# A change to a kernel

A Trainium2 kernel in raw Bass. Each change is traced through the code before it is run; then its result is given, and at the end why.

## The inputs

From the reference program:

~~~python
D_MODEL = 2048
BATCH = 1
SEQ = 256
DEPTH = 2
EPS = 1e-6
POOL_WINDOWS = (2, 4, 8, 16)
POOL_GROUPS = len(POOL_WINDOWS)
POOL_WIDTH = D_MODEL // 2
POOL_GC = POOL_WIDTH // POOL_GROUPS
DSA_HEADS = 16
DSA_HEAD_DIM = 64
DSA_WIDTH = DSA_HEADS * DSA_HEAD_DIM
IDX_HEADS = 16
IDX_DIM = 64
DSA_MAX_TOPK = 256
Q_BLOCK = 128
SWA_Q_HEADS = 32
SWA_KV_HEADS = 4
SWA_HEAD_DIM = 64
SWA_WIDTH = SWA_Q_HEADS * SWA_HEAD_DIM
WINDOW = 128
NUM_BUCKETS = 32
MAX_DISTANCE = 1024
BIAS_HEADS = 32
EVEN_SPLITS = (POOL_WIDTH, POOL_WIDTH,
               DSA_WIDTH, DSA_HEAD_DIM, DSA_HEAD_DIM,
               DSA_WIDTH,
               IDX_HEADS * IDX_DIM, IDX_DIM, IDX_HEADS)
EVEN_IN = sum(EVEN_SPLITS)
EVEN_OUT_IN = POOL_WIDTH + DSA_WIDTH
ODD_SPLITS = (SWA_WIDTH, SWA_KV_HEADS * SWA_HEAD_DIM, SWA_KV_HEADS * SWA_HEAD_DIM, SWA_WIDTH)
ODD_IN = sum(ODD_SPLITS)
DEPTH_2 = 1
N_HEADS = 8
HEAD_DIM = 128
ATTN_W = N_HEADS * HEAD_DIM
MOBA_BLOCK = 256
MOBA_TOPK = 3
LRU_CONV = 4
def setup_inputs(seed=0):
    out = dict(first_inputs(seed))
    for name, value in second_inputs(seed + 1).items():
        if name != "x":
            out[name + "_2"] = value
    return out
def setup_inputs(seed=0):
    import zlib
    import numpy as np
    out = dict(_drawn_inputs(seed))
    spreads = {}
    factors = {'even_norm': 2.721,
     'even_pool_scale': 5.976,
     'even_q_gain': 8.0,
     'even_k_gain': 8.0,
     'odd_norm': 8.0,
     'odd_q_gain': 8.0,
     'odd_k_gain': 8.0,
     'odd_sinks': 8.775,
     'norm_mix_g_2': 12.13,
     'gate_b_2': 30.915,
     'rel_table_2': 200.0,
     'lru_ba_2': 200.0,
     'lru_bx_2': 200.0,
     'norm_mlp_g_2': 110.139,
     'final_g_2': 21.78,
     'lru_conv_b_2': 64.0,
     'lru_lambda_2': 26.472,
     'w_attn_o_2': 7.786,
     'lru_conv_w_2': 8.0,
     'lru_wa_2': 8.0,
     'lru_wx_2': 8.0,
     'w_lru_o_2': 8.0}
    for name, (base, spread) in spreads.items():
        noise = np.random.default_rng([zlib.crc32(name.encode()), seed]).standard_normal(out[name].shape)
        drawn = base * np.exp(spread * noise) if base else spread * noise
        out[name] = jnp.asarray(drawn.astype(out[name].dtype))
    for name, factor in factors.items():
        out[name] = (out[name] * factor).astype(out[name].dtype)
    return out
~~~

## The kernel

This version passes the check below. Parts that the changes do not touch are left out, as marked.

~~~python
import math
from contextlib import ExitStack, contextmanager
import numpy as np
import concourse.bass as bass
from concourse import mybir
F32 = mybir.dt.float32
F32R = mybir.dt.float32r
ALU = mybir.AluOpType
ACT = mybir.ActivationFunctionType
AX_X = mybir.AxisListType.X
P = 128
T = 256
D = 2048
NT = D // P
HALF = NT // 2
UNIT = HALF * T
EPS = 1e-6
NEG = -1.0e30
SUB = 1024
# ... lines 20 to 36 left out
L1_INDEX, L1_QUERIES, L1_ATTEND, L1_POOL = 16, 32, 48, 80
L1_SILU = (58, 65)
L2_SILU = (25, 41, 56, 65)
L2_ORDER = ("q0", "q1", "g0", "q2", "g1", "q3", "g2", "g3")
L2_SUMS = (10, 20, 34, 52)
# ... lines 42 to 52 stand in the diff
for _name, _n in (("g_even", NT), ("g_odd", NT), ("g_mix", NT), ("g_mlp", NT),
                  ("pool_scale", HALF), ("dsa_q", 1), ("dsa_k", 1), ("swa_q", 1), ("swa_k", 1),
                  ("conv_w", 4 * HALF), ("conv_b", HALF), ("ba", HALF),
# ... lines 56 to 58 left out
class Count:
    def __init__(self, sem):
        self.sem, self.base, self.i, self.step = sem, 0, None, 0
    @property
    def value(self):
        return self.base if self.i is None else self.i * self.step + self.base
    def add(self, n=1):
        self.base += n
        return self.value
@contextmanager
def loop(eng, n, steps):
    starts = [c.base for c, _ in steps]
    with eng.Fori(0, n) as i:
        for c, step in steps:
            c.i, c.step = i, step
        yield i
    for (c, step), start in zip(steps, starts):
        assert c.base == start + step, (c.sem, c.base - start, step)
        c.base, c.i = start + n * step, None
class Attention:
# ... lines 79 to 99 left out
    def high_at(self, u):
        last = u == len(self.units) - 1
# ... lines 102 to 116 left out
def build(nc, x_in, w_in, small_in_dram, tables_in, onehot_in, const_in, final_in, gate_in, out):
    n_subs = w_in.shape[0]
# ... lines 119 to 125 left out
    def view(name, shape, offset, dt=F32):
        return nc.alloc_sbuf_tensor_at(name, shape, dt, offset=offset)
    with ExitStack() as ctx:
        def sem(name):
            return ctx.enter_context(nc.semaphore(name))
        X = fixed("X", [P, NT, T])
# ... lines 132 to 138 left out
        G2 = fixed("G2", [P, NT, 2, T], F32R)
        GH, GL = G2[:, :, 0, :], G2[:, :, 1, :]
        s_at = place[0]
        S = fixed("S", [P, 8 * HALF, T])
# ... lines 143 to 202 left out
        MIX = view("MIX", [P, 2, D], s_at)
        SG = view("SG", [P, 2, WIDE], s_at + 4 * 16 * T)
        YT = view("YT", [P, 2, WIDE], s_at + 4 * 20 * T)
        GATE_B = [view(f"GATE_B{k}", [P, D], s_at + 4 * t * T) for k, t in enumerate((24, 56, 32))]
        UT = S[:, 0:2, :]
        UU = S[:, 4:6, :]
        XT = view("XT", [P, 2, D], s_at + 4 * 32 * T)
        GAIN = view("GAIN", [P, D], s_at + 4 * 48 * T)
# ... lines 211 to 217 stand in the diff
                enumerate(((DSA, unit(6)), (SWA, unit(6)), (MOBA, unit(7))))}
        GP = ctx.enter_context(nc.psum_tensor("GP", [P, 2, 4, T], F32))
# ... lines 220 to 226 left out
        def halves_of(block):
            return GP[:, block % 2].rearrange("p (n h) t -> p n h t", h=2)
        raw_full = [sem(f"raw_full{k}") for k in range(AHEAD)]
        hi_ready, lo_ready, subs_used = sem("hi_ready"), sem("lo_ready"), sem("subs_used")
# ... lines 231 to 236 stand in the diff
        gh_ready, gl_ready = sem("gh_ready"), sem("gl_ready")
        sq_ready, ssq_done = sem("sq_ready"), sem("ssq_done")
        var_ready, std_ready = sem("var_ready"), sem("std_ready")
        gate_ready = sem("gate_ready")
        dve_step, pool_step, act_step = sem("dve_step"), sem("pool_step"), sem("act_step")
        consts_set = sem("consts_set")
        rows_done, rows_copied, rows_stored = sem("rows_done"), sem("rows_copied"), sem("rows_stored")
        bias_in = [sem("bias_in0"), sem("bias_in1")]
        idx_ready, idx_free, relu_used = sem("idx_ready"), sem("idx_free"), sem("relu_used")
        score_ready, score_causal = sem("score_ready"), sem("score_causal")
        log_ready, log_free = sem("log_ready"), sem("log_free")
# ... lines 248 to 256 stand in the diff
        silu1, silu2, kv_head_ready = sem("silu1"), sem("silu2"), sem("kv_head_ready")
        once = {n: sem(n) for n in (
# ... lines 259 to 266 left out
        def _(sp):
            for k in range(AHEAD):
                sp.dma_start(X[:, 4 * k:4 * k + 4, :], x_in[:, 4 * k:4 * k + 4, :]).then_inc(x_in_sem[k], 16)
                sp.dma_start(RAW[:, k, :], w_in[k]).then_inc(raw_full[k], 16)
            with sp.Fori(1, n_subs // AHEAD) as i:
# ... lines 272 to 283 stand in the diff
            pt_free = [None]
            def three(o, wh, wl, r2, start, stop):
# ... lines 286 to 288 left out
            def by_halves(o, w, r, start, stop):
                for m in range(2):
                    c = slice(HD * m, HD * m + HD)
                    mm = pe.matmul(o[c], w[:, c], r, start=start, stop=stop, skip_group_check=True)
                return mm
            def take_sub():
# ... lines 295 to 307 stand in the diff
                            pe.wait_ge(done, before + step * (j + 1))
                        pe.wait_ge(hi_ready, sub.value + i + 1)
                        wh = WH[:, (sub.base + i) % AHEAD].rearrange("p (k n) -> p k n", k=4)
                        for k in range(4):
                            if tiles is not None:
                                pe.wait_ge(hl_ready, tiles + 4 * j + k + 1)
                            for n in range(2):
# ... lines 315 to 320 stand in the diff
                            for n in range(2):
                                mm = pe.matmul(ps[:, n, 1, :], wl[:, k, n * P:(n + 1) * P],
                                               R2[:, k0 + 4 * j + k, 0, :], start=False,
# ... lines 324 to 331 stand in the diff
                    return pe.matmul(ps[:, h], R2[:, k0 + 2 * j + k, part, h * P:(h + 1) * P], w[:, k],
                                     start=start, stop=stop, skip_group_check=True)
# ... lines 334 to 342 left out
                for j in range(n - LAST_SUBS if last else n):
                    if first is not None:
                        pe.wait_ge(gl_ready, first + j)
                    pe.wait_ge(hi_ready, sub.value + 1)
                    for k in range(2):
                        if tiles is not None:
                            pe.wait_ge(hl_ready, tiles + 2 * j + k + 1)
# ... lines 350 to 355 left out
                    mm.then_inc(subs_used, 1)
# ... lines 357 to 359 left out
                if last:
                    for h in range(2):
                        for i in range(LAST_SUBS):
                            j, slot = n - LAST_SUBS + i, (sub.base + i) % AHEAD
                            pe.wait_ge(lo_ready, sub.value + i + 1)
# ... lines 365 to 367 left out
                            if h:
                                mm.then_inc(subs_used, 1)
                        if h == 0:
                            mm.then_inc(half_done, 1)
            def gemm_pair(R2, tiles, waits, tick):
# ... lines 373 to 457 left out
            def index(n):
                if n == 0:
                    pe.wait_ge(psum_free, 5)
                if n >= 2:
                    pe.wait_ge(idx_free, n)
                qt, even = [(qt, heads) for qt in (1, 0) for heads in index_banks(qt)][n]
                nk = P * (qt + 1)
                for m, h0 in enumerate(even):
                    for b in range(2):
                        h, r = h0 + b, slice(HD * b, HD * b + HD)
                        mm = pe.matmul(LOG[:, b, m * nk:(m + 1) * nk],
                                       S[r, h // 2, qt * P:(qt + 1) * P], IKT[r, 0:nk],
                                       start=True, stop=True, skip_group_check=True)
                        if m == len(even) - 1:
                            mm.then_inc(idx_ready, 1)
            def tick1(n):
# ... lines 474 to 503 left out
            for half in range(2):
                ps = GP[:, open_block() % 2]
# ... lines 506 to 525 left out
            def tick2(n):
                if n == 3:
                    transposes([KV2[:, 2 + b % 2, (b // 2) * P:(b // 2 + 1) * P] for b in range(4)],
                               (psum_free, L1_BLOCKS + 2), once["v2_transposed"], (once["v2_taken"], 1))
                if n == 4:
                    pe.wait_ge(once["ksq2"], 1)
                    pe.wait_ge(log_free, BEFORE[SWA][1])
                    for a in range(2):
                        r = slice(HD * a, HD * a + HD)
                        mm = pe.matmul(LOG[r, 0, :].rearrange("p (a t) -> p a t", a=2), ones[r, 0:HD],
                                       KSQ2[r, :, :], start=True, stop=True, skip_group_check=True)
                    mm.then_inc(once["ksq2_summed"], 1)
                if n in L2_START:
                    pe.wait_ge(kv_head_ready, L2_START.index(n) + 1)
                attend(SWA, n, half_rows(lambda h: h // 2),
                       lambda h, nk: K2[HD * (h % 2):HD * (h % 2) + HD, h // 8, 0:nk],
                       lambda h, kt: V2[:, kt, h // 16, HD * (h // 8 % 2):HD * (h // 8 % 2) + HD])
                if n in L2_SUMS:
                    j = L2_SUMS.index(n)
                    pe.wait_ge(q2_squared, j + 1)
                    pe.wait_ge(*pt_free[0])
                    for qt in range(2):
                        for t in range(4):
                            c = 8 * qt + 2 * t
                            mm = by_halves(PT[:, 0, c:c + 2], SQ2[:, t, qt * P:(qt + 1) * P], pair[:, :],
                                           start=True, stop=True)
                    mm.then_inc(q2_summed, 1)
                    pt_free[0] = (q2_taken, j + 1)
# ... lines 554 to 560 left out
            def tick3(n):
                if n == MOBA.at[0]:
                    pe.wait_ge(psum_free, L2_BLOCKS + 10)
                attend(MOBA, n, lambda h, qt: S[:, h, qt * P:(qt + 1) * P],
                       lambda h, nk: S[:, HALF + h, 0:nk], lambda h, kt: V3[:, kt, h, :])
            def lru_gates(half):
# ... lines 567 to 579 left out
                mm.then_inc(subs_used, 1)
                sub.add()
            for b in range(20):
                gemm(H2, tick=lambda j: tick3(4 * b + j))
                if 4 * b + 4 in (L3_GATES, L3_GATES + 8):
                    lru_gates((4 * b + 4 - L3_GATES) // 8)
            for B2, k0, ready in ((G2, 0, (gl_ready, 18)), (G2, HALF, (gl_ready, 19))):
                with loop(pe, 4, [(sub, 3 * AHEAD), (blk, 2)]):
                    by_token(H2)
                    pe.wait_ge(*ready)
# ... lines 590 to 601 stand in the diff
            gemm(H2, tiles=48)
            ssq(3)
# ... lines 604 to 618 left out
        def _(act):
            sub, blk = Count(hi_ready), Count(psum_free)
            raw = [Count(raw_full[k]) for k in range(AHEAD)]
            var, used = Count(var_ready), Count(subs_used)
            rounds = [(sub, 16), (blk, 4), (used, 16)] + [(c, 16 * 4) for c in raw]
            def splits(n, tick=None):
                for j in range(n):
                    slot = sub.base % AHEAD
                    act.wait_ge(raw_full[slot], raw[slot].add(16))
                    if sub.i is not None or sub.base >= AHEAD:
                        act.wait_ge(highs_used, sub.value - (AHEAD - 1))
                    act.activation(WH[:, slot], RAW[:, slot], ACT.Copy).then_inc(hi_ready, 1)
                    sub.add()
# ... lines 632 to 638 stand in the diff
                if blk.base:
                    act.wait_ge(psum_free, blk.value)
                blk.add()
                act.activation(LO[:, :, :], halves_of(blk.base - 1)[:, :, 1, :], ACT.Copy).then_inc(lo_taken, 1)
            def wide_splits(n, tick=None):
                splits(n, tick)
                used.add(n)
                blk.add()
            def root(src, dst):
                act.wait_ge(var_ready, var.add())
                act.activation(dst, src, ACT.Sqrt).then_inc(std_ready, 1)
            def token_root():
                root(TF[:, 0:T], TF[:, T:])
            def h_hi(gain, t0, n, ready):
                act.wait_ge(*ready)
                for k in range(n):
                    act.activation(HH[:, bass.ds(t0 + k, 1), :], X[:, bass.ds(t0 + k, 1), :], ACT.Copy,
                                   scale=small[:, bass.ds(t0 + (SMALL[gain] + k), 1)]).then_inc(hh_ready, 1)
# ... lines 657 to 674 left out
            def mix_hi(q, h):
                act.wait_ge(mix_turned, 2 * q + h + 1)
                act.activation(GH[:, 4 * q:4 * q + 4, h * P:(h + 1) * P], PT[:, :, :], ACT.Copy).then_inc(gh_ready, 1)
# ... lines 678 to 739 left out
            def tick1(n):
# ... lines 741 to 757 left out
                if n in L1_SILU:
                    half = L1_SILU.index(n)
                    act.wait_ge(psum_free, 15 + 2 * half)
                    g = S[:, 16 + 4 * half:20 + 4 * half, :]
                    act.activation(g, g, ACT.Silu).then_inc(silu1, 1)
                if n == L1_POOL - 5:
                    act.wait_ge(once["pooled"], 1)
                    act.activation(GH[:, 0:8, :], S[:, 0:8, :], ACT.Copy).then_inc(once["pooled_hi"], 1)
                if n in (L1_POOL - 8, L1_POOL):
                    half = n // L1_POOL
                    act.wait_ge(psum_free, L1_PROJ - 2 + 2 * half)
# ... lines 769 to 772 left out
            for half in range(2):
                wide_splits(1, lambda j: tick1(L1_POOL + half))
                act.wait_ge(psum_free, blk.value)
                act.activation(GH[:, 4 * half:4 * half + 4, :], S[:, 24 + 4 * half:28 + 4 * half, :], ACT.Copy)\
                   .then_inc(gh_ready, 1)
            paired_residual_blocks("g_odd", lambda j: tick1(L1_POOL + 2 + j))
            block_splits()
            token_root()
            block_splits()
            def tick2(n):
# ... lines 783 to 789 stand in the diff
                    act.wait_ge(psum_free, L1_BLOCKS + 4 + 2 * L2_ORDER.index(f"q{j}"))
                    if j:
                        act.wait_ge(q2_summed, j)
                    act.activation(SQ2[:, :, :], S[:, 4 * j:4 * j + 4, :], ACT.Square).then_inc(q2_squared, 1)
                attend(SWA, n)
                if n in L2_SILU:
                    act.wait_ge(psum_free, L1_BLOCKS + 2 + 2 * (n // 8))
                    j = int(L2_ORDER[n // 8 - 1][1])
                    g = S[:, 16 + 4 * j:20 + 4 * j, :]
                    act.activation(g, g, ACT.Silu).then_inc(silu2, 1)
                if n in L2_ROOT:
                    root(q_var[:, 0, :], q_var[:, 1, :])
# ... lines 802 to 818 left out
            def sc_hi(half):
                act.wait_ge(once[f"sc_ready{half}"], 1)
                t = slice(4 * half, 4 * half + 4)
                act.activation(SCH[:, t, :], S[:, 16 + 4 * half:20 + 4 * half, :], ACT.Copy)\
                   .then_inc(once[f"sc_hi{half}"], 1)
            def tick3(n):
                attend(MOBA, n)
                if n == L3_CONV + 16:
                    act.wait_ge(once["xc_ready"], 1)
                    act.activation(XCH[:, :, :], XC, ACT.Copy).then_inc(once["xc_hi"], 1)
                if n == L3_CONV + 17:
                    act.wait_ge(once["abs_lam"], 1)
                    act.activation(SP8[:, 1, :], SP8[:, 0, :], ACT.Exp, scale=-1.0).then_inc(once["exp_lam"], 1)
                if n == L3_GATES:
                    act.wait_ge(subs_used, lru_subs[0])
# ... lines 834 to 874 left out
            def gates():
                act.wait_ge(psum_free, blk.value)
                act.activation(SG[:, :, :], SG[:, :, :], ACT.Sigmoid).then_inc(gate_ready, 1)
# ... lines 878 to 887 left out
            def hidden_hi(t0):
                act.wait_ge(psum_free, blk.value)
                act.activation(GH[:, bass.ds(t0, 2), :], UT, ACT.Square)
                act.activation(UU, UT, ACT.Square).then_inc(gh_ready, 1)
            def take_turned(n):
                q, h = n // 2, n % 2
                act.wait_ge(xt_ready, n + 1)
                act.activation(XT[:, h, WIDE * q:WIDE * q + WIDE].rearrange("p (b t) -> p b t", b=4), PT[:, :, :],
                               ACT.Copy).then_inc(xt_taken, 1)
            def last_square(q, h):
                act.activation(SQ_OUT[:, 2 * q + h, :], XT[:, h, WIDE * q:WIDE * q + WIDE], ACT.Square,
                               accum_out=PART[:, h, q:q + 1]).then_inc(last_squares, 1)
            for g in range(4):
# ... lines 901 to 909 left out
                else:
                    with loop(act, 2, rounds) as i:
                        for b in range(4):
                            block_splits()
                            hidden_hi(8 * i + 2 * b)
                if g < 3:
                    with loop(act, 2, [(sub, 16), (blk, 2), (used, 16)] + [(c, 16 * 4) for c in raw]):
                        for _ in range(2):
# ... lines 918 to 932 stand in the diff
            hh, gh, gr, steps_n = Count(hh_ready), Count(gh_ready), Count(gate_ready), Count(dve_step)
            std, lo = Count(std_ready), Count(lo_taken)
            adds = [(sub, 16), (used, 16), (blk, 4), (steps_n, 4)]
            rounds = adds + [(lo, 4)]
            def splits(n, tick=None):
                for j in range(n):
                    slot = sub.base % AHEAD
                    dve.wait_ge(hi_ready, sub.value + 1)
                    if sub.i is not None or sub.base >= AHEAD:
                        dve.wait_ge(subs_used, sub.value - (AHEAD - 1))
                    dve.tensor_tensor(WL[:, slot], RAW[:, slot], WH[:, slot].bitcast(F32), ALU.subtract)\
                       .then_inc(lo_ready, 1)
# ... lines 945 to 950 stand in the diff
            def block_done(n):
                dve.wait_ge(subs_used, used.add(n))
                blk.add()
                return GP[:, (blk.base - 1) % 2]
            def whole(dst, n=4):
                used.add(n)
                dve.wait_ge(lo_taken, lo.add())
                blk.add()
                return dve.tensor_tensor(dst, halves_of(blk.base - 1)[:, :, 0, :], LO[:, :, :], ALU.add)
# ... lines 960 to 964 left out
            def variance(src, n, var, ready):
                dve.wait_ge(*ready)
                return dve.tensor_scalar(var, src, 1.0 / n, EPS, ALU.mult, ALU.add).then_inc(var_ready, 1)
            def rsqrt_of(var, tmp, y):
                dve.wait_ge(std_ready, std.add())
                step(dve.reciprocal(y, tmp))
                step(dve.tensor_tensor(tmp, y, y, ALU.mult))
                step(dve.tensor_tensor(tmp, tmp, var, ALU.mult))
                step(dve.tensor_scalar(tmp, tmp, -0.5, 1.5, ALU.mult, ALU.add))
                step(dve.tensor_tensor(y, y, tmp, ALU.mult))
# ... lines 975 to 987 left out
            def g_lo(dst, src, hi):
                dve.wait_ge(gh_ready, gh.add())
                dve.tensor_tensor(dst, src, hi.bitcast(F32), ALU.subtract).then_inc(gl_ready, 1)
            def add_wide_residual(t0, subs):
                ps = block_done(subs)
                for k in (0, 2):
                    s = slice(t0 + k, t0 + k + 2)
                    ins = dve.tensor_tensor(X[:, s, :], ps[:, k:k + 2], X[:, s, :], ALU.add)
                ins.then_inc(psum_free, 1)
            def add_residual(t0):
                block_done(4)
# ... lines 999 to 1020 stand in the diff
                splits(1)
                add_wide_residual(4, 2)
# ... lines 1023 to 1033 left out
            def mix_lo(q, h):
                c = slice(h * P, (h + 1) * P)
                g_lo(GL[:, 4 * q:4 * q + 4, c], PT[:, :, :], GH[:, 4 * q:4 * q + 4, c])
# ... lines 1037 to 1111 left out
                if k == 16:
                    splits(1)
# ... lines 1114 to 1125 stand in the diff
            ins.then_inc(psum_free, 1)
            def scores(n):
# ... lines 1128 to 1139 left out
                dve.sem_inc(relu_used, 1)
            def tick1(n):
# ... lines 1142 to 1161 left out
                if n == L1_INDEX + 14:
                    dve.sem_inc(score_ready, 1)
# ... lines 1164 to 1173 left out
                if n == L1_ATTEND:
                    step(dve.tensor_scalar(SCORE[:, :], SCORE[:, :], 0.5 * (TAKEN + FUTURE), NEG, ALU.is_gt,
                                           ALU.mult))
                    dve.sem_inc(once["dsa_operands"], 1)
                attend(DSA, n, lambda h, qt: rq[:, 16 * qt + h:16 * qt + h + 1], gate=silu1,
                       mask=lambda qt: SCORE[:, 0:T] if qt else SCORE[:, T:])
                if n == L1_POOL - 4:
                    dve.wait_ge(once["pooled_hi"], 1)
# ... lines 1182 to 1192 stand in the diff
                    t = 4 * half + k
# ... lines 1194 to 1199 stand in the diff
            splits(4)
            token_norm(1)
# ... lines 1202 to 1204 left out
            def tick2(n):
                if n == 3:
# ... lines 1207 to 1218 stand in the diff
                                                      scalar=gg[r, 1:2], in1=RK2[r, k // 2, :], op0=ALU.mult,
                                                      op1=ALU.mult))
                    dve.sem_inc(kv_head_ready, 1)
                if n in L2_VAR:
                    j = L2_VAR.index(n)
                    variance(PT[:, 0, 0:16], HD, q_var[:, 0, :], (q2_summed, j + 1))
                    dve.wait_ge(var_ready, std.base + 1)
                    dve.sem_inc(q2_taken, 1)
                attend(SWA, n, lambda h, qt: rq[:, 16 * (h // 8) + 8 * qt + h % 8:16 * (h // 8) + 8 * qt + h % 8 + 1],
                       gate=silu2)
                if n - 2 in L2_SUMS:
                    j = L2_SUMS.index(n - 2)
                    y = rq[:, 16 * j:16 * j + 16]
# ... lines 1232 to 1238 stand in the diff
            paired_residual_blocks("g_mix", lambda j: tick2(64 + j))
            splits(4)
            token_norm(2)
            diag = TF[:, 0:T].rearrange("p (h t) -> p h t", h=2)
            step(dve.tensor_tensor(diag, rs[:, :].rearrange("p (h t) -> p h t", h=2),
                                   ident[:, None, :].to_broadcast([P, 2, P]), ALU.mult))
            step(dve.tensor_reduce(rs_tok[:, :], diag, AX_X, ALU.add))
            splits(4)
            for q in range(2):
                if q:
                    splits(8)
                ps = block_done(8).rearrange("p (h n) t -> p h (n t)", h=2)
# ... lines 1251 to 1273 left out
            def sc_product(half):
                sb, conv = S[:, 16 + 4 * half:20 + 4 * half, :], S[:, 48 + 4 * half:52 + 4 * half, :]
                dve.wait_ge(psum_free, L3_BLOCKS - 2 + 2 * half)
                dve.tensor_tensor(sb, sb, conv, ALU.mult)\
                   .then_inc(once[f"sc_ready{half}"], 1)
            def sc_lo(half):
                dve.wait_ge(once[f"sc_hi{half}"], 1)
                t = slice(4 * half, 4 * half + 4)
                dve.tensor_tensor(SCL[:, t, :], S[:, 16 + 4 * half:20 + 4 * half, :], SCH[:, t, :].bitcast(F32),
                                  ALU.subtract).then_inc(once[f"sc_lo{half}"], 1)
# ... lines 1284 to 1300 left out
            def tick3(n):
# ... lines 1302 to 1339 left out
                    dve.tensor_tensor(S[:, 32:40, :], S[:, 32:40, :], S[:, 24:32, :], ALU.mult)\
                       .then_inc(once["lru_ready"], 1)
# ... lines 1342 to 1348 stand in the diff
                    used.add(1)
            sc_product(1)
            sc_lo(1)
            dve.wait_ge(once["sc_lo1"], 1)
            def mix_block(branch, q, tick=None):
                c = bass.ds(WIDE * q, WIDE)
                splits(8, tick)
                ps = block_done(8).rearrange("p (h n) t -> p h (n t)", h=2)
                for h in range(2):
                    ins = dve.scalar_tensor_tensor(out=SG[:, h, :], in0=ps[:, h], scalar=rs_tok[:, h:h + 1],
                                                   in1=GATE_B[branch][:, c], op0=ALU.mult, op1=ALU.add)
                ins.then_inc(psum_free, 1)
# ... lines 1361 to 1381 stand in the diff
                dve.scalar_tensor_tensor(out=UT, in0=UT, scalar=0.0, in1=rs_of(2), op0=ALU.max, op1=ALU.mult)\
                   .then_inc(psum_free, 1)
                g_lo(GL[:, bass.ds(t0, 2), :], UU, GH[:, bass.ds(t0, 2), :])
            for g in range(4):
# ... lines 1386 to 1397 left out
                if g == 0:
                    dve.wait_ge(xt_taken, 2 * ROUNDS)
                if g < 3:
                    with loop(dve, 2, [(sub, 16), (used, 16), (blk, 2)]) as i:
# ... lines 1402 to 1430 stand in the diff
            def step(ins):
                ins.then_inc(pool_step, 1)
                pool.wait_ge(pool_step, steps_n.add())
            def squares(n, ready, groups=4):
                if n:
                    pool.wait_ge(ssq_done, n)
                for j in range(groups):
                    pool.wait_ge(*ready(j))
# ... lines 1439 to 1445 left out
                pool.sem_inc(sq_ready, 1)
# ... lines 1447 to 1460 left out
            pool.sem_inc(consts_set, 1)
# ... lines 1462 to 1529 left out
def weight_stream(a):
# ... lines 1531 to 1534 left out
    subs = [keys.reshape(4, 4, P, 256).transpose(0, 2, 1, 3).reshape(4, P, SUB)]
# ... lines 1536 to 1546 left out
    xr, gr, sb, sc, sx = (blocks(w, r(3072 + 1024 * k, 1024)) for k in range(5))
# ... lines 1548 to 1558 left out
    return np.concatenate(subs, axis=0)
def tiles(v):
# ... lines 1561 to 1584 left out
    ins = [nc.dram_tensor(n, v.shape, F32, kind="ExternalInput").ap() for n, v in arrays.items()]
# ... lines 1586 to 1590 left out
~~~

## The check

Each version is built for the chip and then run in the instruction-level simulator with its race detector on. The run must end, and the outputs must be finite and agree with the reference within bounds. A version can fail by a data race, a semaphore race, a deadlock, NaN or inf, wrong values, a read of memory that it has not written, or a refusal by the build. The simulator fills memory that was never written with NaN and refuses most reads of bytes that still belong to an earlier tile.

## Change 1, to the kernel above

~~~diff
--- before.py
+++ after.py
@@ -42,11 +42,12 @@
 L2_VAR = (11, 21, 35, 52)
 L2_ROOT = (11, 21, 35, 53)
 L2_START = (13, 27, 41, 55)
+L2_KEYS, L2_HEADS = 8, (9, 10, 12, 13)
 L3_CONV, L3_GATES, L3_LRU, L3_SC = 28, 48, 59, 48
 L1_OUT_TILES = (8, 9, 10, 11, 0, 1, 2, 3, 4, 5, 6, 7, 12, 13, 14, 15)
 WIDE = 512
 ROUNDS = D // WIDE
-LAST_SUBS = 1
+LAST_SUBS = 4
 WARM = 24
 SMALL = {}
 N_SMALL = 0
@@ -211,7 +212,7 @@
         Y = view("Y", [P, 2, D], s_at + 4 * 16 * T)
         SQ_OUT = view("SQ_OUT", [P, 2 * ROUNDS, WIDE], h_at)
         PART = view("PART", [P, 2, ROUNDS], s_at + 4 * 12 * T)
-        LAST_RS = view("LAST_RS", [P, 4, 2], s_at + 4 * 13 * T)
+        LAST_RS = view("LAST_RS", [P, 2, 4], s_at + 4 * 13 * T)
         LBUF = {a: view(f"L{n}", [P, 2, 4, T], o) for n, (a, o) in
                 enumerate(((DSA, unit(7)), (SWA, unit(5)), (MOBA, gunit(2))))}
         BBUF = {a: view(f"B{n}", [P, 2, 4, T], o) for n, (a, o) in
@@ -231,6 +232,7 @@
         highs_used = sem("highs_used")
         psum_free, lo_taken = sem("psum_free"), sem("lo_taken")
         consts_in = sem("consts_in")
+        first_left = sem("first_left")
         gain_in, small_in, sq0_ready = sem("gain_in"), sem("small_in"), sem("sq0_ready")
         x_in_sem = [sem(f"x_in{k}") for k in range(4)]
         hh_ready, hl_ready = sem("hh_ready"), sem("hl_ready")
@@ -248,9 +250,9 @@
         max_ready, p_ready = sem("max_ready"), sem("p_ready")
         pt_ready, pt_taken, pv_done = sem("pt_ready"), sem("pt_taken"), sem("pv_done")
         o_ready, ot_ready, ot_taken, gated = sem("o_ready"), sem("ot_ready"), sem("ot_taken"), sem("gated")
-        out_ready, out_done, last_squares = [sem("out_ready0"), sem("out_ready1")], sem("out_done"), sem("last_squares")
+        out_ready, out_done, last_squares = sem("out_ready"), sem("out_done"), sem("last_squares")
         xt_ready, xt_taken, gain_last, last_rs = sem("xt_ready"), sem("xt_taken"), sem("gain_last"), sem("last_rs")
-        half_done, half_added = sem("half_done"), sem("half_added")
+        half_done, half_added, third_ready = sem("half_done"), sem("half_added"), sem("third_ready")
         mix_ready, mix_turned = sem("mix_ready"), sem("mix_turned")
         gate_b_in = [sem(f"gate_b_in{k}") for k in range(3)]
         q2_squared, q2_summed, q2_taken = sem("q2_squared"), sem("q2_summed"), sem("q2_taken")
@@ -272,12 +274,13 @@
                 for k in range(AHEAD):
                     sp.wait_ge(lo_ready, AHEAD * i + (k + 1 - AHEAD))
                     sp.dma_start(RAW[:, k, :], w_in[AHEAD * i + k]).then_inc(raw_full[k], 16)
-            for q in range(ROUNDS):
-                c = slice(WIDE * q, WIDE * q + WIDE)
-                for h in range(2):
-                    sp.wait_ge(out_ready[h], q + 1)
-                    sp.dma_start(out[:, h, c], Y[:, h, c]).then_inc(out_done, 16)
-            sp.wait_ge(out_done, 16 * 2 * ROUNDS)
+            for h in range(2):
+                sp.wait_ge(out_ready, 2 * h + 1)
+                sp.dma_start(out[:, h, 0:2 * WIDE], Y[:, h, 0:2 * WIDE]).then_inc(out_done, 16)
+                sp.wait_ge(third_ready, h + 1)
+                sp.wait_ge(out_ready, 2 * h + 2)
+                sp.dma_start(out[:, h, 2 * WIDE:], Y[:, h, 2 * WIDE:]).then_inc(out_done, 16)
+            sp.wait_ge(out_done, 16 * 4)
         @block.tensor
         def _(pe):
             sub, blk = Count(subs_used), Count(psum_free)
@@ -295,13 +298,15 @@
                 pe.wait_ge(lo_ready, sub.value + 1)
                 return sub.base % AHEAD
             def open_block():
-                if blk.base >= 2:
+                if blk.base == 2 and blk.i is None:
+                    pe.wait_ge(first_left, 1)
+                elif blk.base >= 2:
                     pe.wait_ge(psum_free, blk.value - 1)
                 blk.add()
                 return blk.base - 1
-            def gemm(R2, nkt=NT, k0=0, ready=None, tiles=None, tick=None):
+            def gemm(R2, nkt=NT, k0=0, ready=None, tiles=None, tick=None, after={}):
                 ps = halves_of(open_block())
-                for group in [(j,) for j in range(nkt // 4)] if tick or ready or tiles is not None else [range(nkt // 4)]:
+                for group in [(j,) for j in range(nkt // 4)] if ready or tiles is not None else [range(nkt // 4)]:
                     for i, j in enumerate(group):
                         if ready is not None:
                             done, before, step = ready
@@ -315,6 +320,8 @@
                                 mm = pe.matmul(ps[:, n], wh[:, k, n * P:(n + 1) * P], R2[:, k0 + 4 * j + k],
                                                start=(j == 0 and k == 0), stop=False, skip_group_check=True)
                         mm.then_inc(highs_used, 1)
+                        if tick and j % 2:
+                            tick(j // 2)
                     for j in group:
                         wl = WL[:, take_sub()].rearrange("p (k n) -> p k n", k=4)
                         for k in range(4):
@@ -324,8 +331,10 @@
                                                stop=(4 * j + k == nkt - 1), skip_group_check=True)
                         mm.then_inc(subs_used, 1)
                         sub.add()
-                        if tick:
-                            tick(j)
+                        if j in after:
+                            after[j]()
+                        if tick and j % 2:
+                            tick(2 + j // 2)
             def by_token(R2=G2, n=8, k0=0, first=None, tiles=None, after={}, last=False):
                 ps = GP[:, open_block() % 2].rearrange("p (h n) t -> p h (n t)", h=2)
                 def held(part, h, w, j, k, start=False, stop=False):
@@ -590,12 +599,12 @@
                     by_token(B2, 4, k0)
             def turn_mix(q, h):
                 transposes([MIX[:, h, WIDE * q + b * P:WIDE * q + (b + 1) * P] for b in range(4)],
-                           (mix_ready, q + 1), mix_turned, (gl_ready, 20 + 2 * q + h))
+                           (mix_ready, 2 * q + h + 1), mix_turned, (gl_ready, 20 + 2 * q + h))
             for q in range(ROUNDS):
                 by_token(H2, after={3 + 2 * h: lambda h=h: turn_mix(q - 1, h) for h in range(2)} if q else {})
                 pe.wait_ge(once["sc_lo1"], 1)
                 by_token(SC2, 4)
-            gemm(G2, ready=(gl_ready, 19, 2), tick=lambda j: turn_mix(3, j) if j < 2 else None)
+            gemm(G2, ready=(gl_ready, 19, 2), after={h: lambda h=h: turn_mix(3, h) for h in range(2)})
             for b in range(3):
                 gemm(G2)
             gemms(1, G2)
@@ -632,7 +641,14 @@
                     if tick:
                         tick(j)
             def block_splits(tick=None, subs=4):
-                splits(subs, tick)
+                if tick:
+                    splits(2)
+                    tick(0)
+                    splits(2)
+                    for j in range(1, 4):
+                        tick(j)
+                else:
+                    splits(subs)
                 leave_low(subs)
             def leave_low(subs):
                 act.wait_ge(subs_used, used.add(subs))
@@ -783,7 +799,7 @@
                 if n == 2:
                     act.wait_ge(psum_free, L1_BLOCKS + 1)
                     act.activation(KSQ2[:, :, :], KV2[:, 0:2, :], ACT.Square).then_inc(once["ksq2"], 1)
-                if n == 5:
+                if n == L2_KEYS:
                     root(TF[:, :].rearrange("p (a t) -> p a t", a=2), o_sb[:, :].rearrange("p (a t) -> p a t", a=2))
                 if n + 1 in L2_SUMS:
                     j = L2_SUMS.index(n + 1)
@@ -918,15 +934,16 @@
                             wide_splits(8)
             for q in range(ROUNDS):
                 splits(min(8, n_subs - sub.base))
-                act.wait_ge(half_added, q + 1)
-                last_square(q, 0)
-                act.wait_ge(psum_free, blk.add())
-                last_square(q, 1)
-            root(LAST_RS[:, 0, :], LAST_RS[:, 1, :])
-            act.wait_ge(last_rs, 1)
-            for q in range(ROUNDS):
-                c = slice(WIDE * q, WIDE * q + WIDE)
-                act.activation(Y[:, 0, c], Y[:, 0, c], ACT.Copy, scale=LAST_RS[:, 2, 0:1]).then_inc(out_ready[0], 1)
+                blk.add()
+                for h in range(2):
+                    act.wait_ge(*((psum_free, blk.value) if h else (half_added, q + 1)))
+                    last_square(q, h)
+                    if q == ROUNDS - 1:
+                        root(LAST_RS[:, h, 0:1], LAST_RS[:, h, 1:2])
+                        act.wait_ge(last_rs, h + 1)
+                        c = slice(2 * WIDE, 3 * WIDE)
+                        act.activation(Y[:, h, c], Y[:, h, c], ACT.Copy, scale=LAST_RS[:, h, 2:3])\
+                           .then_inc(third_ready, 1)
         @block.vector
         def _(dve):
             sub, used, blk = Count(lo_ready), Count(subs_used), Count(psum_free)
@@ -945,6 +962,13 @@
                     sub.add()
                     if tick:
                         tick(j)
+            def block_splits(tick):
+                tick(0)
+                tick(1)
+                splits(2)
+                tick(2)
+                splits(2)
+                tick(3)
             def step(ins):
                 ins.then_inc(dve_step, 1)
                 dve.wait_ge(dve_step, steps_n.add())
@@ -999,22 +1023,18 @@
                 ps, s = halves_of(blk.base - 1), bass.ds(t0, 2)
                 step(dve.tensor_tensor(X[:, s, :], ps[:, :, 0, :], X[:, s, :], ALU.add))
                 dve.tensor_tensor(X[:, s, :], ps[:, :, 1, :], X[:, s, :], ALU.add).then_inc(psum_free, 1)
-            def add_tokens(q, last=False):
-                if last and q == ROUNDS - 1:
-                    dve.wait_ge(half_done, 1)
+            def add_tokens(q, half=None):
+                ps = block_done(8).rearrange("p (h n) t -> p h (n t)", h=2)
                 for h in range(2):
-                    if h or not (last and q == ROUNDS - 1):
-                        dve.wait_ge(subs_used, used.value + 8)
                     x = XT[:, h, bass.ds(WIDE * q, WIDE)]
-                    ins = dve.tensor_tensor(x, GP[:, blk.base % 2, 2 * h:2 * h + 2, :].rearrange("p n t -> p (n t)"),
-                                            x, ALU.add)
-                    if last and h == 0:
-                        ins.then_inc(half_added, 1)
+                    ins = dve.tensor_tensor(x, ps[:, h], x, ALU.add)
+                    if half is not None and h == 0:
+                        ins.then_inc(half, 1)
                 ins.then_inc(psum_free, 1)
-                used.add(8)
-                blk.add()
             def paired_residual_blocks(gain, tick):
-                splits(14, tick)
+                for j in range(14):
+                    tick(j)
+                    splits(1)
                 add_wide_residual(0, 14)
                 splits(1)
                 h_lo(gain, 0, 4)
@@ -1114,12 +1134,13 @@
             step(dve.tensor_tensor(S[:, 16:20, :], S[:, 16:20, :], S[:, 24:28, :], ALU.add))
             dve.tensor_tensor(SQACC[:, :, :], S[:, 16:18, :], S[:, 18:20, :], ALU.add).then_inc(sq_ready, 1)
             splits(1)
+            step(whole(S[:, 40:42, :]))
+            dve.sem_inc(first_left, 1)
             dve.wait_ge(small_in, 16)
             dve.tensor_tensor(gg[:, 0:1], col("dsa_q"), col("dsa_k"), ALU.mult)
             step(dve.tensor_tensor(gg[:, 1:2], col("swa_q"), col("swa_k"), ALU.mult))
             splits(2)
             token_norm(0)
-            step(whole(S[:, 40:42, :]))
             step(dve.tensor_tensor(S[:, 40:42, :], S[:, 40:42, :], rs_of(2), ALU.mult))
             for a in range(2):
                 ins = dve.tensor_copy(IKT[HD * a:HD * a + HD, :], EB[0:HD, :])
@@ -1182,11 +1203,10 @@
                     dve.tensor_tensor(GL[:, 0:8, :], S[:, 0:8, :], GH[:, 0:8, :].bitcast(F32), ALU.subtract)\
                        .then_inc(once["pooled_lo"], 1)
             for b in range(20):
-                splits(4, lambda j: tick1(4 * b + j))
+                block_splits(lambda j: tick1(4 * b + j))
                 t0 = 8 * (0, 1, 3, 2, 4)[b // 4] + 2 * (b % 4)
                 times_rs(S[:, t0:t0 + 2, :])
             for half in range(2):
-                splits(1, lambda j: tick1(L1_POOL + half))
                 ps = block_done(1)
                 dve.wait_ge(once["silu_pool"], half + 1)
                 for k in range(4):
@@ -1194,6 +1214,7 @@
                     ins = dve.scalar_tensor_tensor(out=S[:, 24 + t, :], in0=ps[:, k], scalar=col("pool_scale", t),
                                                    in1=S[:, 32 + t, :], op0=ALU.mult, op1=ALU.mult)
                 ins.then_inc(psum_free, 1)
+                splits(1, lambda j: tick1(L1_POOL + half))
                 t = slice(4 * half, 4 * half + 4)
                 g_lo(GL[:, t, :], S[:, 24 + 4 * half:28 + 4 * half, :], GH[:, t, :])
             paired_residual_blocks("g_odd", lambda j: tick1(L1_POOL + 2 + j))
@@ -1207,12 +1228,12 @@
                     dve.wait_ge(once["v2_transposed"], 1)
                     dve.tensor_copy(V2[:, :, :, :].rearrange("p a b c -> p (a b) c"), PT[:, :, :])\
                        .then_inc(once["v2_taken"], 1)
-                if n == 5:
+                if n == L2_KEYS:
                     rsqrt(LOG[:, 0, :].rearrange("p (a t) -> p a t", a=2), HD,
                           TF[:, :].rearrange("p (a t) -> p a t", a=2),
                           o_sb[:, :].rearrange("p (a t) -> p a t", a=2), RK2[:, :, :], (once["ksq2_summed"], 1))
-                if n in (6, 9, 12, 13):
-                    k = (6, 9, 12, 13).index(n)
+                if n in L2_HEADS:
+                    k = L2_HEADS.index(n)
                     r = slice(HD * (k % 2), HD * (k % 2) + HD)
                     for a in range(2):
                         step(dve.scalar_tensor_tensor(out=K2[HD * a:HD * a + HD, k, :], in0=KV2[r, k // 2, :],
@@ -1232,7 +1253,7 @@
                     rsqrt_of(q_var[:, 0, :], q_var[:, 1, :], y)
                     step(dve.tensor_scalar(y, y, HD ** -0.5, None, ALU.mult))
             for b in range(16):
-                splits(4, lambda j: tick2(4 * b + j))
+                block_splits(lambda j: tick2(4 * b + j))
                 name = L2_ORDER[b // 2]
                 t0 = 4 * int(name[1]) + (NT if name[0] == "g" else 0) + 2 * (b % 2)
                 times_rs(S[:, t0:t0 + 2, :])
@@ -1342,7 +1363,7 @@
                 if k == 18:
                     g_lo(GL[:, 8:16, :], S[:, 32:40, :], GH[:, 8:16, :])
             for b, t0 in enumerate(8 * u + 2 * k for u in (3, 5, 6, 4, 2) for k in range(4)):
-                splits(4, lambda j: tick3(4 * b + j))
+                block_splits(lambda j: tick3(4 * b + j))
                 times_rs(S[:, t0:t0 + 2, :])
                 if 4 * b + 4 in (L3_GATES, L3_GATES + 8):
                     splits(1)
@@ -1361,21 +1382,26 @@
                 splits(4)
                 ps = block_done(4).rearrange("p (h n) t -> p h (n t)", h=2)
                 dve.wait_ge(gate_ready, gr.add())
-                y = YT if branch else MIX[:, :, c]
                 for h in range(2):
-                    ins = dve.tensor_tensor(y[:, h], ps[:, h], SG[:, h, :], ALU.mult)
-                ins.then_inc(psum_free, 1)
-                if branch:
-                    dve.wait_ge(psum_free, blk.value)
-                    return dve.tensor_tensor(MIX[:, :, c], MIX[:, :, c], YT[:, :, :], ALU.add)
+                    y = YT[:, h] if branch else MIX[:, h, c]
+                    ins = dve.tensor_tensor(y, ps[:, h], SG[:, h, :], ALU.mult)
+                    if h:
+                        ins.then_inc(psum_free, 1)
+                    if branch:
+                        if h:
+                            dve.wait_ge(psum_free, blk.value)
+                        else:
+                            step(ins)
+                        ins = dve.tensor_tensor(MIX[:, h, c], MIX[:, h, c], y, ALU.add)
+                    if branch == 2:
+                        ins.then_inc(mix_ready, 1)
             for branch in range(2):
                 dve.wait_ge(gate_b_in[branch], 16)
-                with loop(dve, 4, [(sub, 12), (used, 12), (blk, 2), (gr, 1)]) as i:
+                with loop(dve, 4, [(sub, 12), (used, 12), (blk, 2), (gr, 1)] + [(steps_n, 1)] * branch) as i:
                     mix_block(branch, i)
             dve.wait_ge(gate_b_in[2], 16)
             for q in range(ROUNDS):
-                mix_block(2, q, lambda j: mix_lo(q - 1, j // 2 - 1) if q and j in (3, 5) else None)\
-                    .then_inc(mix_ready, 1)
+                mix_block(2, q, lambda j: mix_lo(q - 1, j // 2 - 1) if q and j in (3, 5) else None)
             residual_blocks("g_mlp")
             def hidden(t0):
                 step(whole(UT))
@@ -1402,29 +1428,36 @@
                         for b in range(2):
                             splits(8)
                             add_tokens(2 * i + b)
-            def last_gain(q, h):
+            def last_gain(q):
                 c = slice(WIDE * q, WIDE * q + WIDE)
-                return dve.tensor_tensor(Y[:, h, c], XT[:, h, c], GAIN[:, c], ALU.mult)
+                return dve.tensor_tensor(Y[:, :, c], XT[:, :, c], GAIN[:, None, c].to_broadcast([P, 2, WIDE]), ALU.mult)
             dve.wait_ge(gain_last, 16)
-            for q in range(ROUNDS):
+            def last_norm(h):
+                dve.wait_ge(last_squares, 2 * ROUNDS - 1 + h)
+                n = LAST_RS[:, h]
+                step(dve.tensor_reduce(n[:, 3:4], PART[:, h, :], AX_X, ALU.add))
+                dve.tensor_scalar(n[:, 0:1], n[:, 3:4], 1.0 / D, EPS, ALU.mult, ALU.add).then_inc(var_ready, 1)
+                rsqrt_of(n[:, 0:1], n[:, 1:2], n[:, 2:3])
+                dve.sem_inc(last_rs, 1)
+                dve.tensor_scalar(Y[:, h, 0:2 * WIDE], Y[:, h, 0:2 * WIDE], n[:, 2:3], None, ALU.mult)\
+                   .then_inc(out_ready, 1)
+                c = slice(3 * WIDE, 4 * WIDE)
+                dve.scalar_tensor_tensor(out=Y[:, h, c], in0=XT[:, h, c], scalar=n[:, 2:3], in1=GAIN[:, c],
+                                         op0=ALU.mult, op1=ALU.mult).then_inc(out_ready, 1)
+            for q in range(ROUNDS - 1):
                 splits(min(8, n_subs - sub.base))
-                add_tokens(q, last=True)
+                add_tokens(q, half_added)
                 if q:
-                    last_gain(q - 1, 0)
-                    last_gain(q - 1, 1)
+                    last_gain(q - 1)
+            splits(n_subs - sub.base)
             dve.wait_ge(psum_free, blk.value)
-            last_gain(ROUNDS - 1, 0)
-            step(last_gain(ROUNDS - 1, 1))
-            dve.wait_ge(last_squares, 2 * ROUNDS)
-            step(dve.tensor_reduce(LAST_RS[:, 3, :], PART[:, :, :], AX_X, ALU.add))
-            dve.tensor_scalar(LAST_RS[:, 0, :], LAST_RS[:, 3, :], 1.0 / D, EPS, ALU.mult, ALU.add)\
-               .then_inc(var_ready, 1)
-            rsqrt_of(LAST_RS[:, 0, :], LAST_RS[:, 1, :], LAST_RS[:, 2, :])
-            dve.sem_inc(last_rs, 1)
-            for q in range(ROUNDS):
-                c = slice(WIDE * q, WIDE * q + WIDE)
-                dve.tensor_scalar(Y[:, 1, c], Y[:, 1, c], LAST_RS[:, 2, 1:2], None, ALU.mult)\
-                   .then_inc(out_ready[1], 1)
+            step(last_gain(ROUNDS - 2))
+            for h in range(2):
+                dve.wait_ge(*((subs_used, used.value + 8) if h else (half_done, 1)))
+                x = XT[:, h, 3 * WIDE:]
+                dve.tensor_tensor(x, GP[:, blk.base % 2, 2 * h:2 * h + 2, :].rearrange("p n t -> p (n t)"), x, ALU.add)\
+                   .then_inc(psum_free if h else half_added, 1)
+                last_norm(h)
         @block.gpsimd
         def _(pool):
             steps_n = Count(pool_step)
~~~

### Trace

1. The diff in order:
   - constants: `L2_KEYS`, `L2_HEADS`, and `LAST_SUBS` 1 to 4
   - `LAST_RS` becomes [P,2,4]; new `first_left` and `third_ready`; a single `out_ready`
   - SP stores: four instead of eight
   - PE `open_block`, `gemm` (tick positions, `after`), `turn_mix` counts
   - ACT `block_splits`, its `n == L2_KEYS` root, and its tail
   - DVE `block_splits`, `add_tokens`, paired ticks, the early `whole`, the pool halves, `mix_block`, and the tail with `last_norm`

2. Can `first_left` let PE overwrite block 0 in `GP[:, 0]` too soon? ACT reads the low halves before `lo_taken`. DVE's `step(whole(S[:, 40:42, :]))` waits for `lo_taken` and then for its own completion, and only then runs `dve.sem_inc(first_left, 1)`. Both readers are finished. Block 3 still waits `psum_free` 2. ACT's `LO` rewrite still waits `psum_free` 1, through `if blk.base`. So only block 2 opens earlier, on banks already read.

3. Can the early `whole` hang? It needs block 0's four lows, hence four DVE splits before it, plus ACT's `leave_low`. The earlier DVE splits and ACT's order around its first root are left out. In the printed layer-2 opening, ACT runs `block_splits()` before `token_root()`. No printed line shows a cycle. If `whole` ends, four splits came before it, and `splits(2)` follows with no block taken between, so DVE enters the 20 blocks at least two subs ahead.

4. PE per ticked block now runs hi0, hi1, T0, hi2, hi3, T1, lo0, lo1, T2, lo2, lo3, T3. From `j % 2`, `tick(j // 2)` gives 0 and 1 and `tick(2 + j // 2)` gives 2 and 3, in order. A call with both `ready` and `tick` would give 0, 2, 1, 3; the printed `ready` call was moved to `after`, so it has no tick.

5. Does the split order form a cycle? `AHEAD` is 4, from `X[:, 4 * k:4 * k + 4, :]` over 16 tiles. With DVE two ahead, its block b is T0, T1, s2, s3, T2, s0', s1', T3. PE T0 and T1 need no new low; lo0 and lo1 exist already; lo2 and lo3 follow T1.
   DVE's s0' needs ACT's next-block highs before T3. If ACT is also two ahead, it runs s2, s3, T0, s0', s1', T1, T2, T3. Its s0' waits `highs_used` 4b+1 and s1' waits 4b+2, both met by PE before T0. Their RAW loads wait for lows 4b+1 and 4b+2, split in the previous block. ACT's lead is set in omitted lines, though `splits(min(8, n_subs - sub.base))` on both engines is consistent with a lead. The printed pieces admit an order with no cycle.

6. Paired blocks: DVE now does `tick(j)` then `splits(1)`. Before trip j, subs up to j+1 are split. At j=0 lows 0 and 1 exist, at j=7 lows 7 and 8, at j=13 low 13. A DVE tick waiting on PE after low j is served.

7. Pool halves: `block_done(1)` now precedes `splits(1)`. Is its sub split? By the lead of at least two, yes: one is consumed, one is restored, and the second half sees the same. `silu_pool` 1 comes from ACT's n=72 and 2 from n=80; the second half follows DVE's tick 80. PE's position of tick 80 against its matmul is omitted. The write to `S[:, 24 + t]` overwrites pool input, whose use ended before `pooled`, already behind `pooled_hi`.

8. Layer 2 keys: PE's n=4 sum lands in `LOG[:, 0, :]`, and DVE reads it at n=8 instead of 5. Could SWA logits overwrite it? `L2_START[0]` is 13, where PE waits for `kv_head_ready`. K2 is built at 9, 10, 12 and 13 from RK2 finished at 8, so heads 1 to 4 precede the waits at 13, 27, 41 and 55. ACT and DVE moved the root together, so `var_ready` and `std_ready` keep their order, with 11 next.

9. `mix_block`: branch 0 writes MIX directly. For branches 1 and 2, h=0 uses `step(ins)` before reading YT, and h=1 waits `psum_free` at `blk.value`. Branch 1's loop adds `[(steps_n, 1)] * branch`, matching one `step` per trip; branch 0 adds none. Branch 2 increments `mix_ready` twice per q: for q=0, 1 and 2; q=2, 5 and 6; q=3, 7 and 8. `turn_mix` waits `2 * q + h + 1`, exactly these. DVE adds carry one increment each.

10. PE's last block: subs 0 to 3 run normally, then four slots are held through h=0 and h=1. DVE's last split needs `subs_used` at n-4 of this block, which the first four supply. `half_done` fires after the h=0 matmuls. Each h is 512 fp32 words, 2 KiB, its own bank, so DVE reading h=0 while PE writes h=1 touches different banks. The Trainium skill's PSUM page says different banks do not collide. The held branch prints no `gl_ready` wait; the final call is omitted, but its tiles would have been waited for in the group's first column block.

11. DVE's tail: for q=0 to 2, `add_tokens(q, half_added)` then `last_gain(q - 1)`. Is XT for q-1 visible? Block q's `subs_used` depends on lows split after `add_tokens(q - 1)`, so that wait orders it. Then `step(last_gain(2))` completes Y's earlier quarters. In the loop over g, `add_tokens` still adds 8 and 1 per call, so 16 and 2 hold.

12. `last_norm(0)` waits `last_squares` 7: ACT's order is q0h0 to q3h0, so the seventh is q3h0; the eighth is q3h1. ACT's square of q=3, h=0 waits `half_added` 4, incremented by the h=0 add. DVE then sets variance, ACT roots, DVE finishes under `step` and increments `last_rs`; ACT scales Y's third quarter. Nothing in h=0 needs h=1, so no cycle. DVE's read of the new `XT` quarter is ordered through ACT's `last_squares`.

13. Stores: `out_ready` is 1, 2 for h=0 and 3, 4 for h=1, all DVE in order; `third_ready` is separate on ACT. SP waits 2h+1, then h+1 and 2h+2, and finally 64 for four DMAs. All of Y is covered: 0:1024 and 1024:2048. `LAST_RS` stays 32 bytes, and its slices are legal [P,1] scalars. The broadcast `GAIN[:, None, c]` has the same form as the existing `ident[:, None, :]`.

14. Forecast: no fault is found in printed lines. The riskiest access is DVE reading the h=0 half of the last block while PE is writing; `dve.wait_ge(*((subs_used, used.value + 8) if h else (half_done, 1)))` and separate banks close it. The residual risk is deadlock through the tick reorder or early `whole`, in omitted lines. The change should pass.

Verdict before the run: it passes the check (chance of passing: 79 in 100).

### Result

The version passed the check. It also gave the right result on a Trainium2 chip.

## Why change 1 passed

A near version deadlocked:

~~~text
DeadlockException: Deadlock detected!
simulate(): machine quiescent with 10 timeline(s) still parked — deadlock:
  Core 0: PE waits for DVE, DVE waits for ACT, ACT waits for PE.
  The program has branches, so an instruction said to be still to come may never run.
  Core 0: PE is stuck at I-8922 (EventSemaphore, just before kernel.py:320): gl_ready (Sem122) is 26 and must be >= 27. DVE I-19361 (TensorTensor, kernel.py:1012) would add 1, but DVE is stuck at it; 20 more instructions would add to it.
[cut]
~~~

From that version to this one (the hunks that bear on the fault; one other is left out):

~~~diff
--- before.py
+++ after.py
@@ -305,5 +305,5 @@
                 blk.add()
                 return blk.base - 1
-            def gemm(R2, nkt=NT, k0=0, ready=None, tiles=None, tick=None):
+            def gemm(R2, nkt=NT, k0=0, ready=None, tiles=None, tick=None, after={}):
                 ps = halves_of(open_block())
                 for group in [(j,) for j in range(nkt // 4)] if ready or tiles is not None else [range(nkt // 4)]:
@@ -332,4 +332,6 @@
                         mm.then_inc(subs_used, 1)
                         sub.add()
+                        if j in after:
+                            after[j]()
                         if tick and j % 2:
                             tick(2 + j // 2)
@@ -598,10 +600,10 @@
             def turn_mix(q, h):
                 transposes([MIX[:, h, WIDE * q + b * P:WIDE * q + (b + 1) * P] for b in range(4)],
-                           (mix_ready, q + 1), mix_turned, (gl_ready, 20 + 2 * q + h))
+                           (mix_ready, 2 * q + h + 1), mix_turned, (gl_ready, 20 + 2 * q + h))
             for q in range(ROUNDS):
                 by_token(H2, after={3 + 2 * h: lambda h=h: turn_mix(q - 1, h) for h in range(2)} if q else {})
                 pe.wait_ge(once["sc_lo1"], 1)
                 by_token(SC2, 4)
-            gemm(G2, ready=(gl_ready, 19, 2), tick=lambda j: turn_mix(3, j) if j < 2 else None)
+            gemm(G2, ready=(gl_ready, 19, 2), after={h: lambda h=h: turn_mix(3, h) for h in range(2)})
             for b in range(3):
                 gemm(G2)
~~~

The change moves `tick` inside `gemm`. It now fires only where `j % 2`: `tick(j // 2)` after the highs and `tick(2 + j // 2)` after the lows. The call most exposed is `gemm(G2, ready=(gl_ready, 19, 2), ...)`, whose own work feeds its waits. Before group j it waits 19 + 2(j + 1): 21, 23, 25, 27. The values 26 and 27 come from the two halves of `turn_mix(3, h)`, since 20 + 2*3 + h is 26 and 27.

Here `after={h: lambda h=h: turn_mix(3, h) for h in range(2)}`, run by `if j in after:`, issues both turns after the lows of groups 0 and 1, ahead of the wait for 27.

The near version kept `tick=lambda j: turn_mix(3, j) if j < 2 else None`. Group 1 then runs `tick(0)`, but `tick(1)` comes only after group 3's highs, behind that wait. The message shows it: `gl_ready` is 26 and must be >= 27. DVE's I-19361 is very likely `mix_lo(3, 1)`, waiting for ACT's `mix_hi`, which waits `mix_turned` 8, PE's unissued turn.

The earlier passing kernel was safe because `tick(j)` followed every group's lows. The rule comes from the code and the message: a producer on the same engine must precede its consumer's wait.

The trace in hindsight. The forecast was right. Step 4 is the deciding one and goes half way. It derives the order 0, 2, 1, 3 for a call with `ready` and `tick` and sees that the call "was moved to `after`". It never sets the wait for 27 against `turn_mix(3, 1)`, so the deadlock that the move avoids is not named. Step 9 counts `mix_ready` correctly, not `gl_ready`. Step 14 names the last block's bank split as riskiest; the near version's deadlock does not bear on it, and the passing run found no fault there.



Steps 3, 5, 6 and 7 rest on left-out lines: ACT's lead, DVE's early splits, PE's place for tick 80, and which buffer is the pool input. Step 8 leans on left-out `attend`. The pass settles the deadlock doubts of steps 3, 5 and 14 for this version.

To carry over. When a callback inside a loop moves to other trips, list for every caller the trip at which each call fires, and check that it precedes any wait in that same loop which the callback's own work must satisfy.
